# A change to a kernel

A Trainium2 kernel in raw Bass. Each change is traced through the code before it is run; then its result is given, and at the end why.

## The inputs

From the reference program:

~~~python
D_MODEL = 1024
BATCH = 1
SEQ = 128
DEPTH = 2
DEC_BATCH = 1
DEC_SEQ = 128
PAST_LEN = 128
GRID_W = 64
N_BRANCH = 4
BR_W = D_MODEL // N_BRANCH
MLA_HEADS = 4
MLA_NOPE = 64
MLA_ROPE = 32
MLA_QK = MLA_NOPE + MLA_ROPE
MLA_V = BR_W // MLA_HEADS
MLA_Q_LORA = 256
MLA_KV_LORA = 128
SC_W = BR_W
SC_K = 3
NA_HEADS = 4
NA_HD = BR_W // NA_HEADS
NA_W = NA_HEADS * NA_HD
NA_WIN_R = 8
NA_WIN_C = 16
CF_W = BR_W
CF_K = 31
D_FF = 3584
N_EXPERTS = 8
TOP_K = 2
D_FF_E = 3584
N_DENSE = (DEPTH + 1) // 2
N_MOE = DEPTH // 2
ROPE_THETA = 10000.0
EPS = 1e-6
Q_BLOCK = 128
DENSE_SWEEP_KEYS = 2048
_S1 = MLA_Q_LORA
_S2 = _S1 + MLA_KV_LORA + MLA_ROPE
_S3 = _S2 + 3 * SC_W
_S4 = _S3 + 3 * NA_W
_S5 = _S4 + 2 * CF_W
IN_COLS = _S5 + N_BRANCH * D_MODEL
IN_SPLITS = (_S1, _S2, _S3, _S4, _S5)
kernel_name = 'hybrid_diffusion_mla_natten_conv_step'
~~~

The reference program's inputs, by name, type and shape:

~~~text
x_prompt: float32 [1, 128, 1024]
x_sample: float32 [1, 128, 1024]
cache_mla_ckv: float32 [1, 2, 128, 128]
cache_mla_kpe: float32 [1, 2, 128, 32]
cache_na_k: float32 [1, 2, 128, 4, 64]
cache_na_v: float32 [1, 2, 128, 4, 64]
c: float32 [1, 1024]
c_ctx: float32 [1024]
w_ada: float32 [2, 1024, 6144]
b_ada: float32 [2, 6144]
g_norm1: float32 [2, 1024]
w_in: float32 [2, 1024, 6560]
g_qa: float32 [2, 256]
w_uq: float32 [2, 256, 384]
g_kva: float32 [2, 128]
w_ukv: float32 [2, 128, 512]
g_mla_q: float32 [2, 96]
g_mla_k: float32 [2, 96]
sc_w: float32 [2, 3, 256]
g_na_q: float32 [2, 64]
g_na_k: float32 [2, 64]
na_rpb: float32 [2, 4, 15, 31]
cf_w: float32 [2, 31, 256]
cf_b: float32 [2, 256]
cf_ln_g: float32 [2, 256]
cf_ln_b: float32 [2, 256]
w_br: float32 [2, 4, 256, 1024]
w_o: float32 [2, 1024, 1024]
g_norm2: float32 [2, 1024]
w_ff_gate: float32 [1, 1024, 3584]
w_ff_up: float32 [1, 1024, 3584]
w_ff_down: float32 [1, 3584, 1024]
w_router: float32 [1, 1024, 8]
w_e_gate: float32 [1, 8, 1024, 3584]
w_e_up: float32 [1, 8, 1024, 3584]
w_e_down: float32 [1, 8, 3584, 1024]
~~~

## The kernel

This version passes the check below. Parts that the changes do not touch are left out, as marked.

~~~python
import concourse.bass as bass
from concourse import mybir
from contextlib import ExitStack
F32 = mybir.dt.float32
F32R = mybir.dt.float32r
I32 = mybir.dt.int32
ALU = mybir.AluOpType
ACT = mybir.ActivationFunctionType
AX = mybir.AxisListType
P = 128
D = 1024
KT = D // P
# ... lines 13 to 23 left out
CHUNKS = DFF // 512
NEXP = 8
STRIP = 32
# ... lines 27 to 32 left out
TURNED_STRIPS = 3
# ... lines 34 to 40 left out
def strips_of(i):
    return ITEM_STRIPS[i] if isinstance(i, int) and i < NEXP else OVER_STRIPS
# ... lines 43 to 45 left out
def strips_before(i):
    return strips_of(i - 1) if isinstance(i, int) else TURNED_STRIPS
# ... lines 48 to 61 left out
M_TOK, M_SC, M_CF, M_GATE, M_BR, M_O, M_HALVES = 0, 5, 8, 10, 26, 30, 34
# ... lines 63 to 81 left out
def lone_bank(ch):
    return (B_GATE, B_UP, B_LATE, B_LATE_UP)[ch // 2]
def short_bank(ch):
    return (B_GATE, B_UP, B_LATE, B_LATE_UP)[ch % 4] if ch < CHUNKS - 1 else B_LATE
# ... lines 86 to 89 left out
def e_place(j, i):
    if isinstance(i, int) and i == 0:
        return j % FIRST_SLOTS
    return E_RING[(LOADS * (i - 1) + j if isinstance(i, int) else LOADS * (FIXED - 1) + j % LOOP_SLOTS) % E_SLOTS]
# ... lines 94 to 97 left out
    if q == STEPS - 1:
        return ("gate", "up")[r // 4], q, r % 4, None
    if q % 2 == 0:
        return ("up", "gate")[r // 4], q, r % 4, None
    return ("gate", "up")[r % 4 // 2], q, r % 2, r // 4
def split_end(kind, q):
    return max(m for m in range(8 * q, 8 * q + 8) if split_part(m)[0] == kind) + 1
B_GATE, B_UP, B_TURN, B_Y, B_SIDE, B_LAST = 0, 1, 2, 3, 5, 7
B_LATE, B_LATE_UP = B_SIDE, B_SIDE + 1
UP_PARTS = (B_GATE, B_UP, B_LATE)
Y_PARTS = (B_Y, B_Y + 1, B_LAST)
SCATTER_BANKS = (B_Y, B_Y + 1, B_Y, B_Y + 1)
SCATTER_LAST = (B_TURN, B_GATE, B_Y, B_Y + 1)
E_SELECT = 2
MIXER = [("tok", 0, 2), ("na_qk", 0, 2), ("na_v", 0, 1), ("sc", 0, 2), ("sc", 1, 1), ("cf", 0, 2)] \
    + [("gates", c, 2) for c in range(8)] + [("branch", c, 2) for c in range(2)] + [("out", c, 2) for c in range(2)]
ADA_LEAD = (0, 2, 1, 3)
ADA_FIRST = len(ADA_LEAD)
ADA_MIX = {6: 4, 22: 5, 24: 6, 26: 7, 28: 8, 30: 9}
ADA_FF = {0: [(0, 10), (0, 11)]}
for _n, (_k, _c) in enumerate([("gate", 1), ("gate", 2), ("down", 0), ("gate", 3), ("down", 1), ("gate", 4),
# ... lines 119 to 129 left out
def plan_slots():
    slots = []
    for l in range(DEPTH):
# ... lines 133 to 138 left out
        if l == 0:
            for j, (kind, c) in enumerate(FFN):
# ... lines 141 to 149 left out
ADA_UNIT = []
MIX, FF = [[], []], []
for _s, (_kind, _l, _i, _n) in enumerate(SLOTS):
# ... lines 153 to 166 left out
def merged_at(h):
    first = 2 * (h - M_BR) - 2
    return range(max(first, 0), KT if h == M_O - 1 else first + 2)
# ... lines 170 to 172 left out
def build(nc, x_prompt, x_sample, cache_mla_ckv, cache_mla_kpe, cache_na_k, cache_na_v, c, c_ctx,
# ... lines 174 to 177 left out
    with ExitStack() as ctx:
        def sb(name, shape, dt=F32):
            return ctx.enter_context(nc.sbuf_tensor(name, shape, dt))
        def sem(name):
# ... lines 182 to 192 left out
        small = sb("small", [P, 192])
        itab = sb("itab", [1, 2 + ITEMS], I32)
        minus_half = sb("minus_half", [P, 1])
# ... lines 196 to 220 left out
        xe_lo = sb("xe_lo", [P, KT, P], F32R)
        xe_hi = sb("xe_hi", [P, KT, P], F32R)
        ps = ctx.enter_context(nc.psum_tensor("ps", [P, 8, 512], F32))
# ... lines 224 to 258 left out
        xe = KTf[:, 0:KT * P].rearrange("p (k s) -> p k s", k=KT)
# ... lines 260 to 263 left out
        kpc = small[:, 128:160]
# ... lines 265 to 271 left out
        wr = qk[:, 0:64].rearrange("p (k e) -> p k e", k=KT)
# ... lines 273 to 281 left out
        earlier = QTf[:, 256:320].rearrange("p (e f) -> p e f", e=NEXP)
# ... lines 283 to 290 left out
        both = qk[:, 528:528 + 2 * VIRT].rearrange("p (t e) -> p t e", t=2)
# ... lines 292 to 294 left out
        before = big[:, 2048:2048 + 64 * LEVELS * LEVELS].rearrange("p (a e) -> p a e", a=8 * LEVELS)
# ... lines 296 to 302 left out
        raw_landed = [sem(f"raw_landed{i}") for i in range(RAW)]
        e_landed = [sem(f"e_landed{i}") for i in range(E_SLOTS)]
        (hi_piece, lo_piece, piece_used, consts_in, x_in, cond_in, vrow_in, small_in,
# ... lines 306 to 308 left out
         proj_read, pair_sum, merged_f, merged_hi, merged_lo, wo_read) = map(sem, (
# ... lines 310 to 313 left out
             "proj_read pair_sum merged_f merged_hi merged_lo wo_read").split())
        (stats_in, squared, qa_normed, na_ready, hank_in, bias_turned, bias_kept, latent_turned, latent_kept,
# ... lines 316 to 318 left out
         stored) = map(sem, (
             "stats_in squared qa_normed na_ready hank_in bias_turned bias_kept latent_turned latent_kept "
             "qkv_done qkv_kept qk_ready heads_turned heads_kept scores_done max_done exp_done "
             "probs_turned probs_kept o_done o_scaled o_turned o_hi o_lo b_ready b_hi b_lo cf_used "
             "conv_v conv_ready ln_sum ln_sq_done ln_sqsum ln_ms ln_sdone ln_z ln_th ln_o d_hi d_lo "
             "stored").split())
# ... lines 325 to 335 stand in the diff
            if kind == "ada":
                return (8, 512), cols(w_ada, l, 512 * i, 512)
            if kind == "tok":
                return (8, 416), cols(w_in, l, C_QA, 416)
            if kind == "na_qk":
                return (8, 512), cols(w_in, l, C_NA, 512)
# ... lines 342 to 399 left out
        def _(sp):
# ... lines 401 to 403 left out
            for s, (kind, l, i, n) in enumerate(SLOTS):
# ... lines 405 to 425 left out
            def item_loads(e, i):
                for j, (kind, ch) in enumerate(E_LOADS):
# ... lines 428 to 448 left out
                    elif j == RAW + 2:
                        sp.wait_ge(stored, 64 * DEPTH)
                        sp.wait_ge(res_turned, 4)
# ... lines 452 to 462 left out
            for r in range(4):
                half = slice(512 * (r // 2), 512 * (r // 2) + 512)
                sp.wait_ge(out_ready, r + 1)
                sp.dma_start((y_prompt, y_sample)[r % 2][0, :, half], acc[:, r % 2, half]).then_inc(y_stored, 16)
            sp.wait_ge(y_stored, 64)
            sp.wait_ge(stored, 64 * DEPTH)
        @block.gpsimd
        def _(pool):
            pool.memset(cond32[:, :, :], 0.0).then_inc(setup, 1)
            pool.memset(ones[:, :], 1.0).then_inc(setup, 1)
            pool.memset(minus_half[:, :], -0.5).then_inc(setup, 1)
            pool.memset(scpad[:, :, :, :], 0.0).then_inc(setup, 1)
            pool.memset(cfpad[:, :, :, :], 0.0).then_inc(setup, 1)
            def load_vectors(l):
                for src, at, n in ((g_norm1[l], V_N1, 8), (g_norm2[l], V_N2, 8), (g_qa[l], V_QA, 2),
                                   (cf_b[l], V_CFB, 2), (cf_ln_g[l], V_LNG, 2), (cf_ln_b[l], V_LNB, 2)):
                    pool.dma_start(vrow[at:at + n, :], src.rearrange("(k p) -> k p", p=P)).then_inc(vrow_in, 16)
# ... lines 480 to 545 left out
        def _(act):
# ... lines 547 to 550 left out
            def hi(H, c_):
# ... lines 552 to 556 left out
                act.activation(h, part, ACT.Copy).then_inc(hi_piece, 1)
            act.wait_ge(cond_turned, 1)
            act.activation(small[:, 64:80], ps[:, 7, 0:16], ACT.Tanh, scale=0.5).then_inc(cond_th, 1)
            def keep_x():
                for b in range(4):
                    act.wait_ge(x_turned, b + 1)
                    act.activation(flat2(xT[:, 2 * b:2 * b + 2, :]), ps[:, b, :], ACT.Copy).then_inc(x_kept, 1)
# ... lines 564 to 573 left out
            def keep_vectors(m):
                dst, n = (badaT[:, m // 2, :], 48) if m % 2 else (vecT[:, m // 2, :], V_ROWS)
                act.wait_ge(v_turned, m + 1)
                act.activation(dst, ps[:, vector_bank(m), 0:n], ACT.Copy).then_inc(v_kept, 1)
            def keep_ada(a):
# ... lines 579 to 581 left out
                act.activation(ada_row(a), ps[:, ada_bank(a), :], ACT.Copy).then_inc(ada_kept, 1)
# ... lines 583 to 588 left out
            def keep_heads(u, d, first):
                act.wait_ge(heads_turned, 2 * u + (1 if first else 2))
# ... lines 591 to 597 left out
                else:
                    act.activation(KTf[0:d, 1024:1536], ps[0:d, 4, :], ACT.Copy).then_inc(heads_kept, 1)
            def exps(u, scale):
                act.wait_ge(max_done, u + 1)
                for s in range(3):
                    for h in range(HEADS):
# ... lines 604 to 606 left out
                        act.activation(Pr[:, s, h, :], src, ACT.Exp, bias=small[:, 60 + b:61 + b], scale=scale,
                                       accum_out=small[:, 76 + b:77 + b]).then_inc(exp_done, 1)
# ... lines 609 to 617 left out
            def mixer_task(l, h):
# ... lines 619 to 625 left out
                if h == 3:
# ... lines 627 to 632 left out
                    act.activation(ckvT, ps[:, 5, 0:384], ACT.Copy).then_inc(latent_kept, 1)
                if h == 4:
# ... lines 635 to 639 left out
                    for s in range(2):
                        act.activation(KV[:, s, :], ps[:, 4 + s, :], ACT.Copy).then_inc(qkv_kept, 1)
                    act.wait_ge(qkv_kept, 5 * l + 2)
                    act.activation(heads_sq, qk[:, 0:768], ACT.Square).then_inc(squared, 1)
                if h == 5:
                    act.wait_ge(qkv_done, 2 * l + 2)
                    act.activation(KV[:, 2, :], ps[:, 4, :], ACT.Copy).then_inc(qkv_kept, 1)
# ... lines 647 to 665 left out
                if h == 12:
                    keep_probs(2 * l)
                    act.wait_ge(b_ready, l + 1)
                    act.activation(br_hi[:, 2:4, :], bc[:, 0:2, :], ACT.Copy).then_inc(b_hi, 1)
# ... lines 670 to 684 left out
                if h == 24:
# ... lines 686 to 688 left out
                    act.activation(flat2(br_hi[:, 6:8, :]), ln_sq, ACT.Copy, scale=0.5).then_inc(d_hi, 1)
# ... lines 690 to 700 left out
            def ff_task(hh):
                kind, ch = FFN[hh // 2]
                q = hh % 2
                if kind == "gate":
# ... lines 705 to 707 left out
                    act.activation(ff_act[:, q, :], ps[:, q, :], ACT.Silu).then_inc(ff_act_done, 1)
                if kind == "up":
# ... lines 710 to 713 left out
                    act.activation(flat2(br_hi[:, a:a + 2, :]), ff_hid[:, q, :], ACT.Copy)\
# ... lines 715 to 757 left out
            act.activation(small[:, 190:191], minus_half[:, :], ACT.Exp)
            def split_hi(m):
# ... lines 760 to 762 left out
                act.activation(h, part, ACT.Copy).then_inc(hi_piece, 1)
            act.wait_ge(stored, 64 * DEPTH)
            for n, b in enumerate(RES_BANKS):
                t, half = res_part(n)
                dst = gate2[t] if n >= 4 else acc[:, t, :]
                act.wait_ge(res_turned, n + 1)
                act.activation(dst[:, 512 * half:512 * half + 512], ps[:, b, :], ACT.Copy).then_inc(res_kept, 1)
            for m in range(3):
                split_hi(m)
            act.wait_ge(hF_done, 16)
            for n, b in enumerate((0, 2, 1, 3)):
                act.wait_ge(h2_turned, n + 1)
                half = slice(64 * (b % 2), 64 * (b % 2) + 64)
                act.activation(h2tok[:, b // 2, :].rearrange("t (k q) -> t q k", k=KT)[:, half, :],
                               ps[:, 4 + b, :].rearrange("t (q k) -> t q k", k=KT), ACT.Copy)\
# ... lines 778 to 783 stand in the diff
                act.activation(xe[:, :, 0:STRIP * S].rearrange("p (b k) s -> p b k s", b=2),
                               ps[:, B_SIDE:B_SIDE + 2, 0:4 * STRIP * S].rearrange("p b (k s) -> p b k s", k=4),
                               ACT.Copy).then_inc(xe_kept, 1)
            def moved(dst, to, n, src):
                return act.activation(dst[to:to + n, :], src, ACT.Copy)
            def first_expert(more):
                def silu(ch, bank, used):
                    act.wait_ge(piece_used, 2 * HALVES + used)
                    act.activation(e_gates[ch % 2][:, :], ps[:, bank, :], ACT.Silu).then_inc(up_parted, 1)
                def keep_hidden(ch):
                    act.wait_ge(e_turn, ch + 1)
                    act.activation(hidT[:, ch % 2, :, :], ps[:, B_TURN, :].rearrange("p (k s) -> p k s", k=4),
                                   ACT.Copy).then_inc(e_kept, 1)
                for q in range(STEPS):
# ... lines 798 to 805 left out
                    if q == 2:
                        act.wait_ge(selT_t, 1)
                        act.activation(selT[:, :], ps[:, B_LAST, 0:NT], ACT.Copy).then_inc(selT_kept, 1)
# ... lines 809 to 811 left out
                keep_gathered(2, more)
                act.wait_ge(down_done, CHUNKS)
                act.activation(y_tok[:, 0:512], ps[:, B_Y, :], ACT.Copy).then_inc(y_first, 1)
                act.activation(y_tok[:, 512:1024], ps[:, B_Y + 1, :], ACT.Copy).then_inc(y_kept, 1)
            def experts(i, u, more):
                S = strips_of(i)
                rows = STRIP * S
                def silu(ch, bank):
                    act.wait_ge(gate_done, i * CHUNKS + (ch + 1 - CHUNKS))
                    return act.activation(e_gates[ch % 2][0:rows, :], ps[0:rows, bank, :], ACT.Silu)
                def up_moved(n, t):
                    act.wait_ge(part_done, u * (3 * PAIRS + 3) + (3 * n + t + 1))
                    return moved(up_part, STRIP * t, STRIP, ps[rows:P, UP_PARTS[t], :])
                def short_ready(ch):
# ... lines 826 to 829 left out
                    moved(up_part, 0, rows, ps[rows:P, short_bank(ch), :]).then_inc(up_parted, 1)
                def lone_ready(ch):
                    at = 2 * STRIP * (ch % 2)
                    bank = lone_bank(ch)
                    act.wait_ge(gate_done, i * CHUNKS + (ch + 1 - CHUNKS))
                    act.activation(e_gates[ch % 2][0:rows, :], ps[at:at + STRIP, bank, :], ACT.Silu)
# ... lines 836 to 838 left out
                    moved(up_part, 0, rows, ps[at + STRIP:at + 2 * STRIP, bank, :]).then_inc(up_parted, 1)
                def keep_hidden(ch):
                    turned = rows if isinstance(i, int) else STRIP * TURNED_STRIPS
                    act.wait_ge(e_turn, i * CHUNKS + (ch + 1))
                    act.activation(hidT[:, ch % 2, :, 0:turned],
                                   ps[:, B_TURN, 0:4 * turned].rearrange("p (k s) -> p k s", k=4),
                                   ACT.Copy).then_inc(e_kept, 1)
                for p in range(PAIRS):
# ... lines 847 to 862 left out
                    if p == 0:
                        turned = rows if isinstance(i, int) else STRIP * TURNED_STRIPS
                        act.wait_ge(selT_t, i + 1)
                        if not isinstance(i, int) or i:
                            act.wait_ge(sc_fill, i * 4)
                        act.activation(selT[0:turned, :], ps[0:turned, B_LAST, 0:NT], ACT.Copy).then_inc(selT_kept, 1)
# ... lines 869 to 885 left out
                if isinstance(i, int):
                    keep_gathered(i + 2, more)
                else:
                    act.wait_ge(xe_t, i + 2)
                    act.activation(xe[:, :, 0:STRIP * more],
                                   ps[:, B_LATE_UP, :].rearrange("p (k s) -> p k s", k=KT),
                                   ACT.Copy).then_inc(xe_kept, 1)
                act.wait_ge(down_done, i * CHUNKS + CHUNKS)
                act.activation(y_tok[0:rows, 0:512], ps[0:rows, B_Y, :], ACT.Copy).then_inc(y_first, 1)
                if S == 4:
                    act.activation(y_tok[0:rows, 512:1024], ps[0:rows, B_Y + 1, :], ACT.Copy).then_inc(y_kept, 1)
                else:
                    if S == 3:
                        for t in range(3):
                            ins = moved(y_part, STRIP * t, STRIP, ps[rows:P, Y_PARTS[t], :])
                        ins.then_inc(y_parted, 1)
# ... lines 902 to 911 stand in the diff
            act.wait_ge(tab_done, 1)
            n_items = act.value_load(itab[0:1, 0:1], min_val=NEXP, max_val=ITEMS)
            with act.Fori(THREES, n_items - OTHERS) as u:
                experts(u + OTHERS, u, OVER_STRIPS)
        @block.vector
        def _(dve):
# ... lines 918 to 923 left out
            def lo(H, c_):
                part, h, w = piece(H, c_)
                dve.wait_ge(hi_piece, 2 * H + c_ + 1)
                tt(w, part, h.bitcast(F32), ALU.subtract).then_inc(lo_piece, 1)
            dve.wait_ge(cond_th, 1)
            dve.wait_ge(setup, 1)
            link(ts(small[:, 64:80], small[:, 64:80], 0.5, 0.5, ALU.mult, ALU.add))
            tt(cond32[:, :, 0:2], small[:, 64:80].rearrange("p (g k) -> p k g", g=2),
# ... lines 932 to 944 left out
            def norm_scale(n, k, count):
                l, s = divmod(n, 2)
                dve.wait_ge(mod_kept, (k // 2 + 2, 10, 16, 24)[n])
                at = (V_N2 if s else V_N1) + k
                link(stt(scaleT[:, s, k:k + count, :], modT[:, l, 24 * s + 8 + k:24 * s + 8 + k + count, :], 1.0,
                         vecT[:, l, at:at + count].unsqueeze(2).to_broadcast([P, count, 2]), ALU.add, ALU.mult))
# ... lines 951 to 960 left out
            def norm_lo(n, k):
                dve.wait_ge(h_hi, 4 * n + k // 2 + 1)
                tt(hT_lo[:, k:k + 2, :], hF[:, k:k + 2, :], hT_hi[:, k:k + 2, :].bitcast(F32), ALU.subtract)\
# ... lines 964 to 967 left out
            def norm_apply(n, H=None):
                norm_scale(n, 0, KT)
# ... lines 970 to 972 left out
                for k in range(0, KT, 2):
                    if k + 2 < KT:
# ... lines 975 to 983 left out
            def first_norm():
                norm_root_inverse(0)
                for k in range(0, KT, 2):
# ... lines 987 to 1000 left out
            def latents(l):
# ... lines 1002 to 1006 left out
                ts(small[:, 2:4], small[:, 2:4], 1.0 / KVL, EPS, ALU.mult, ALU.add).then_inc(stats_in, 1)
# ... lines 1008 to 1013 left out
            def head_stats(l):
# ... lines 1015 to 1029 left out
                ts(small[:, 8:28], small[:, 8:28], 1.0 / QK, EPS, ALU.mult, ALU.add).then_inc(stats_in, 1)
# ... lines 1031 to 1066 left out
            def na_stats(l):
# ... lines 1068 to 1071 left out
                ts(small[:, 32:48], small[:, 32:48], 1.0 / HD, EPS, ALU.mult, ALU.add).then_inc(stats_in, 1)
# ... lines 1073 to 1082 left out
            def softmax_max(u, scale):
# ... lines 1084 to 1099 left out
                ts(small[:, 68:72], small[:, 96:100], -scale, None, ALU.mult).then_inc(max_done, 1)
# ... lines 1101 to 1138 left out
            def mixer_task(l, h):
# ... lines 1140 to 1225 left out
                if M_BR <= h < M_O:
# ... lines 1227 to 1232 left out
                    for j in merged_at(h):
                        dve.wait_ge(merged_hi, 8 * l + j + 1)
                        stt(hT_lo[:, j, :], gates[:, 0, j, :], 0.5, hT_hi[:, j, :].bitcast(F32), ALU.mult,
                            ALU.subtract).then_inc(merged_lo, 1)
# ... lines 1237 to 1306 left out
            dve.tensor_copy(lg_row[0:NEXP, :], ps[0:NEXP, 0, 0:NT]).then_inc(lg_kept, 1)
            dve.wait_ge(lg_turned, 1)
# ... lines 1309 to 1321 left out
            dve.tensor_reduce(tq[:, 4:6], tmp, AX.X, ALU.add).then_inc(gap_done, 1)
            iota = consts[:, K_IOTA:K_IOTA + P]
            def slots_of(dst, src, q, S, done):
                rows = STRIP * S
# ... lines 1326 to 1328 left out
                ins.then_inc(done, 1)
# ... lines 1330 to 1333 left out
            dve.wait_ge(pair_exp, 1)
# ... lines 1335 to 1391 left out
            def slot_table(values):
                if 0 in values:
                    dve.memset(tab[:, :, :, ITEMS:ITEMS + 1], 0.0)
                for q in values:
# ... lines 1396 to 1400 left out
                    else:
                        link(tt(both[:, :, NEXP:2 * NEXP], vals[:, 0, :, :],
                                cap.unsqueeze(1).to_broadcast([P, 2, NEXP]), ALU.subtract))
# ... lines 1404 to 1409 left out
            def add_scattered(i, done, parts=range(4), banks=SCATTER_BANKS):
                for r in parts:
                    half = slice(512 * (r // 2), 512 * (r // 2) + 512)
                    part = acc[:, r % 2, half]
                    gated = ps[:, banks[r], :]
                    dve.wait_ge(sc_fill, i * 4 + (r + 1))
                    tt(gated, gated, gate2[r % 2][:, half], ALU.mult).then_inc(sc_gated, 1)
                    dve.wait_ge(sc_gated, i * 4 + (r + 1))
                    tt(part, gated, part, ALU.add).then_inc(done, 1)
            def four(a):
                return a.rearrange("r (q k) -> r q k", k=4)
            def experts(i, u, more):
                S = strips_of(i)
                rows = STRIP * S
                prior = None if isinstance(i, int) and i == 0 else i - 1 if isinstance(i, int) else u + (OTHERS - 1)
                if prior is not None:
                    add_scattered(prior, item_added, range(2))
                for ch in range(CHUNKS):
                    dve.wait_ge(up_parted, i * CHUNKS + (ch + 1))
                    final = ch == CHUNKS - 1
                    if S <= 2 or S == 3 and (ch % 2 or final):
                        up = up_part[0:rows, :]
                    else:
                        dve.wait_ge(up_done, i * CHUNKS + (ch + 1 - CHUNKS))
                        up = ps[0:rows, B_LATE_UP if ch % 2 else B_UP, :]
                    if S == 3 and final:
                        dve.wait_ge(up_done, i * CHUNKS + (ch + 1 - CHUNKS))
                        tt(up, ps[0:rows, B_UP, :], up, ALU.add).then_inc(up_sum, 1)
                        dve.wait_ge(up_sum, u + 1)
                    tt(e_hiddens[ch % 2][0:rows, :].rearrange("r (k q) -> r q k", k=4), four(up),
                       four(e_gates[ch % 2][0:rows, :]), ALU.mult).then_inc(e_hid, 1)
                    if ch == 1 and prior is not None:
                        add_scattered(prior, item_added, range(2, 4))
                    if ch == E_SELECT + 1 and more is not None:
                        dve.wait_ge(selT_t, i + 1)
                        if isinstance(i, int) and i == FIXED - 1:
                            dve.memset(selg[:, :, OVER_CAP:STRIP * TURNED_STRIPS], 0.0)
                        select(i + 1, more)
                if S == 3:
                    dve.wait_ge(y_parted, u + 1)
                    tt(y_tok[0:rows, 512:1024], ps[0:rows, B_Y + 1, :], y_part[0:rows, :], ALU.add)\
                        .then_inc(y_kept, 1)
            def split_lo(m):
                _, part, h, w = split_piece(m)
                dve.wait_ge(hi_piece, 2 * HALVES + m + 1)
                tt(w, part, h.bitcast(F32), ALU.subtract).then_inc(lo_piece, 1)
            def first_hidden(ch, used):
                dve.wait_ge(up_parted, ch + 1)
                dve.wait_ge(piece_used, 2 * HALVES + used)
                tt(e_hiddens[ch % 2].rearrange("r (k q) -> r q k", k=4),
                   four(ps[:, B_LATE_UP if ch % 2 else B_UP, :]), four(e_gates[ch % 2]), ALU.mult).then_inc(e_hid, 1)
            def first_expert(more):
                for q in range(STEPS):
# ... lines 1463 to 1466 left out
                    if q == 4:
                        slot_table((0, 1))
                    if q == 5:
                        slot_table((2,))
                        dve.wait_ge(selT_t, 1)
                        select(1, more)
# ... lines 1473 to 1488 stand in the diff
            for i in range(1, FIXED):
                experts(i, threes_before(i), strips_of(i + 1))
            n_items = dve.value_load(itab[0:1, 0:1], min_val=NEXP, max_val=ITEMS)
            with dve.Fori(THREES, n_items - OTHERS) as u:
                experts(u + OTHERS, u, OVER_STRIPS)
            last = dve.value_load(itab[0:1, 1 + ITEMS:2 + ITEMS], min_val=NEXP - 1, max_val=ITEMS - 1)
            add_scattered(last, out_ready, range(4), SCATTER_LAST)
        @block.tensor
        def _(pe):
            mm = pe.matmul
            def mm3(out, a_hi, a_lo, b_hi, b_lo, start, stop, shared=False):
                mm(out, a_hi, b_hi, start=start, stop=False, skip_group_check=shared)
                mm(out, a_hi, b_lo, start=False, stop=False, skip_group_check=shared)
                return mm(out, a_lo, b_hi, start=False, stop=stop, skip_group_check=shared)
# ... lines 1503 to 1506 left out
            def keep_busy(bank, count, at=0):
                for _ in range(count):
                    mm(ps[:, bank, at:at + 256], consts[:, K_UP:K_UP + P], consts[:, K_ID:K_ID + 256], start=True,
                       stop=True)
# ... lines 1511 to 1533 left out
            def ada(a):
# ... lines 1535 to 1552 left out
                for r in range(2):
                    for j in range(4):
                        k = 4 * r + j
                        ins = mm(ps[32 * j:32 * j + 32, bank, :], cond32[:, k, :], raw[:, s % RAW, 512 * k:512 * k + 512],
                                 start=(r == 0), stop=(r == 1))
                ins.then_inc(ada_used, 1)
            def stat(n, pairs=range(4)):
                for p in pairs:
                    pe.wait_ge(sq_done, 4 * n + p + 1)
                    for k in (2 * p, 2 * p + 1):
                        ins = mm(ps[:, 0, 0:NT], ones[:, :], sq[:, k, :], start=(k == 0), stop=(k == KT - 1))
# ... lines 1564 to 1625 left out
            def attention_step(l, h):
# ... lines 1627 to 1653 left out
                if h == 5:
                    pe.wait_ge(qkv_kept, 5 * l + 4)
                    mm(ps[:, 4, :], ckvT[:, 256:384], wukv[:, :], start=True, stop=True).then_inc(qkv_done, 1)
# ... lines 1657 to 1757 left out
            def ff(hh):
# ... lines 1759 to 1765 left out
                if kind == "gate":
                    done = [ADA_UNIT.index(u) for n in ADA_FF if 0 < n < hh for u in ADA_FF[n]]
                    if done:
                        pe.wait_ge(mod_kept, max(done) + 1)
                for c_ in range(2):
                    pe.wait_ge(lo_piece, 2 * FF[hh] + c_ + 1)
                    _, wh, wl = piece(FF[hh], c_)
                    if kind == "down":
                        x = 4 * (ch % 2) + 2 * q + c_
                        first, last = (ch, q, c_) == (0, 0, 0), (ch, q, c_) == (CHUNKS - 1, 1, 1)
# ... lines 1776 to 1781 left out
                    else:
                        bank = 2 * (kind == "up") + q
                        for k in range(KT):
# ... lines 1785 to 1788 left out
                            ins = mm3(ps[:, bank, NT * c_:NT * c_ + NT], wh[:, k, :], wl[:, k, :],
                                      hT_hi[:, k, :], hT_lo[:, k, :], k == 0, k == KT - 1)
# ... lines 1791 to 1807 left out
            keep_busy(2, 4)
            ada(3)
            keep_busy(2, 1)
            turn_ada(3)
            keep_busy(2, 5)
            for H in range(HALVES):
# ... lines 1814 to 1821 left out
                if n:
                    keep_busy(7, 6)
# ... lines 1824 to 1829 left out
            for n, b in enumerate(RES_BANKS):
                t, half = res_part(n)
                if n >= 6:
                    pe.wait_ge(res_kept, RES_BANKS.index(b) + 1)
                for k in range(4 * half, 4 * half + 4):
# ... lines 1835 to 1837 left out
                    else:
                        ins = mm(out, modT[:, 1, 40 + k, t:t + 1].to_broadcast([P, P]), ident, start=True, stop=True)
                ins.then_inc(res_turned, 1)
            pe.wait_ge(router_in, 32)
            for p in range(4):
                pe.wait_ge(hF_done, 12 + p + 1)
                for k in (2 * p, 2 * p + 1):
                    ins = mm(ps[0:NEXP, 0, 0:NT], wr[:, k, :], hF[:, k, :], start=(k == 0), stop=(k == KT - 1))
                if p == 3:
                    ins.then_inc(lg_done, 1)
                if p % 2 == 0:
                    pe.wait_ge(res_kept, 4 if p == 0 else 8)
                for g in range(2):
# ... lines 1851 to 1854 left out
                    if p == 3 and g == 0:
                        pe.wait_ge(lg_kept, 1)
                        for t in range(2):
                            ins = turn(ps[:, 2, 8 * t:8 * t + 8], lg_row[0:NEXP, tok(t)])
                        ins.then_inc(lg_turned, 1)
            keep_busy(1, 3)
            pe.wait_ge(mask_done, 1)
            upper = consts[:, K_UP:K_UP + P]
            mm(ps[:, 1, 0:16], upper, mask.rearrange("p t e -> p (t e)"), start=True, stop=False)
            mm(ps[:, 1, 8:16], ones[:, :], mask[:, 0, :], start=False, stop=True).then_inc(pos_done, 1)
            mm(ps[:, 3, 16:24], ones[:, :], mask[:, 0, :], start=True, stop=False)
            mm(ps[:, 3, 16:24], ones[:, :], mask[:, 1, :], start=False, stop=True).then_inc(counted, 1)
            pe.wait_ge(h2_kept, 4)
            def gather(n, S, turned, first=B_SIDE, per=4):
                rows = STRIP * S
                pe.wait_ge(sel_done, n)
                for k in range(KT):
# ... lines 1872 to 1877 stand in the diff
                    ins = turn(ps[0:STRIP * turned, B_LAST, TOK * t:TOK * t + TOK], selg[:, t, 0:STRIP * turned])
                ins.then_inc(selT_t, 1)
            def strip(bank, t):
                return ps[STRIP * t:STRIP * t + STRIP, bank, :]
            def landed(kind, ch, i, u):
                j, w = e_load(kind, ch, i)
                place = e_place(j, i)
                if isinstance(i, int):
# ... lines 1886 to 1891 left out
            def gate_up(S, q, i, u):
# ... lines 1893 to 1895 left out
                first, last = q % 2 == 0, q % 2 == 1 or single
                k0, depth = (0, KT) if single else (4 * (q % 2), 4)
# ... lines 1898 to 1901 left out
                if S > 2 and q and first:
# ... lines 1903 to 1905 left out
                if S == 4:
                    for n in range(wide):
                        for w, bank, done in ((wg, (B_GATE, B_LATE)[n], gate_done), (wu, (B_UP, B_LATE_UP)[n], up_done)):
                            for k in range(depth):
                                for t in range(4):
                                    ins = mm(strip(bank, t), tokens(k0 + k, t), cols(w, k, n), start=first and k == 0,
                                             stop=last and k == depth - 1)
                            if last:
                                ins.then_inc(done, 1)
                if S == 3 and single:
                    for r in range(12):
                        t, k = divmod(r, 4)
                        ins = mm(strip(UP_PARTS[t], 3), tokens(4 + k, t), wu[:, 4 + k, :], start=(k == 0),
# ... lines 1919 to 1922 left out
                        for t in range(3):
                            ins = mm(strip(bank, t), tokens(k, t), w[:, k, :], start=(k == 0), stop=(k == end))
                        if k == end and r >= 7:
                            ins.then_inc(gate_done if r == 7 else up_done, 1)
                if S == 3 and not single:
                    for r in range(12):
                        n, k = divmod(r, 4)
                        w, half, bank, done = ((wg, 0, B_GATE, gate_done), (wu, 0, B_UP, up_done),
                                               (wg, 1, B_LATE, gate_done))[n]
                        ins = mm(strip(UP_PARTS[n], 3), tokens(k0 + k, n), cols(wu, k, 1), start=first and k == 0,
# ... lines 1933 to 1935 left out
                        for t in range(3):
                            ins = mm(strip(bank, t), tokens(k0 + k, t), cols(w, k, half), start=first and k == 0,
# ... lines 1938 to 1940 left out
                        if last and k == 3:
                            ins.then_inc(done, 1)
                if S == 2:
                    for n in range(wide):
                        bank = short_bank(ch + n)
                        for k in range(depth):
                            for t in range(2):
                                ins = mm(strip(bank, t), tokens(k0 + k, t), cols(wg, k, n), start=first and k == 0,
# ... lines 1949 to 1956 left out
                if S == 1:
                    for k in range(depth):
                        end = last and k == depth - 1
                        for n in range(wide):
                            for w, s, done in ((wg, 2 * n, gate_done), (wu, 2 * n + 1, up_done)):
                                ins = mm(strip(lone_bank(ch), s), tokens(k0 + k, 0), cols(w, k, n),
                                         start=first and k == 0, stop=end)
                                if end:
                                    ins.then_inc(done, 1)
                if not last:
                    ins.then_inc(step_done, 1)
            def split_gate_up(q):
# ... lines 1969 to 1971 left out
                for m in range(8 * q, 8 * q + 8):
# ... lines 1973 to 1975 left out
                    for x in range(2):
# ... lines 1977 to 1982 left out
                        bank = ((B_GATE, B_LATE), (B_UP, B_LATE_UP))[kind == "up"][n]
                        ins = mm3(ps[:, bank, :], xe_hi[:, k, :], xe_lo[:, k, :], wh_x, wl_x, k == 0, k == KT - 1)
                    ins.then_inc(piece_used, 1)
            def turn_hidden(S, ch, i):
                rows = STRIP * (S if isinstance(i, int) else TURNED_STRIPS)
                pe.wait_ge(e_hid, i * CHUNKS + (ch + 1))
                for k in range(4):
                    ins = turn(ps[:, B_TURN, rows * k:rows * k + rows], e_hiddens[ch % 2][0:rows, P * k:P * k + P])
                ins.then_inc(e_turn, 1)
            def down(S, ch, i, u):
                pe.wait_ge(e_kept, i * CHUNKS + (ch + 1))
                wd = landed("down", ch, i, u)
                first, last = ch == 0, ch == CHUNKS - 1
# ... lines 1996 to 1999 left out
                if first and (not isinstance(i, int) or i):
                    pe.wait_ge(item_added, i * 4)
                rounds = max(4, 2 * S)
                for r in range(rounds):
                    if r == rounds - (1 if S <= 2 else 2) and not last:
                        turn_hidden(S, ch + 1, i)
                    if S == 1:
                        for n in range(2):
                            ins = mm(strip(B_Y + n, n), hidden(r, 0), half(r, n), start=first and r == 0,
                                     stop=last and r == 3)
                        continue
                    if S == 2:
                        for t in range(4):
                            ins = mm(strip(B_Y + t // 2, t), hidden(r, t % 2), half(r, t // 2), start=first and r == 0,
# ... lines 2014 to 2016 left out
                    for t in range(S):
                        ins = mm(strip(B_Y + n, t), hidden(k, t), half(k, n), start=first and k == 0,
                                 stop=last and k == (1 if n and S == 3 else 3))
                    if S == 3:
                        t, k = divmod(r, 2)
                        ins = mm(strip(Y_PARTS[t], 3), hidden(2 + k, t), half(2 + k, 1), start=first and k == 0,
                                 stop=last and k == 1)
                ins.then_inc(down_done, 1)
            def scatter(i, S, parts=range(4), banks=SCATTER_LAST):
                rows = STRIP * S
                if 0 in parts:
                    pe.wait_ge(y_first, i + 1)
                    pe.wait_ge(selT_kept, i + 1)
                for r in parts:
                    if r == (2 if banks == SCATTER_LAST else 0):
                        pe.wait_ge(y_kept, i + 1)
                    mm(ps[:, banks[r], :], selT[0:rows, TOK * (r % 2):TOK * (r % 2) + TOK],
                       y_tok[0:rows, 512 * (r // 2):512 * (r // 2) + 512], start=True, stop=True).then_inc(sc_fill, 1)
# ... lines 2035 to 2041 stand in the diff
                        pe.wait_ge(e_hid, i * CHUNKS + 4)
                        gather(i + 2, more, TURNED_STRIPS, B_LATE_UP, KT)
                    gate_up(S, q, i, u)
                    if q == 0 and prior is not None:
                        scatter(prior, strips_before(i), range(2), SCATTER_BANKS)
                    if q == 1:
                        if prior is not None:
                            pe.wait_ge(item_added, i * 4 - 2)
                            scatter(prior, strips_before(i), range(2, 4), SCATTER_BANKS)
                        turn_hidden(S, 0, i)
                    if q > 1:
                        down(S, q - 2, i, u)
                down(S, CHUNKS - 2, i, u)
                if isinstance(i, int):
                    pe.wait_ge(selT_kept, i + 1)
# ... lines 2057 to 2066 stand in the diff
                if q > 1:
                    down(4, q - 2, 0, 0)
            down(4, CHUNKS - 2, 0, 0)
            pe.wait_ge(selT_kept, 1)
            gather(2, strips_of(1), strips_of(1))
            down(4, CHUNKS - 1, 0, 0)
            for i in range(1, FIXED):
                experts(i, threes_before(i), strips_of(i + 1))
# ... lines 2075 to 2078 left out
            scatter(last, TURNED_STRIPS)
# ... lines 2080 to 2084 left out
def shape_constants():
# ... lines 2086 to 2097 left out
    for a, pos in enumerate((n // GRID_W, n % GRID_W)):
# ... lines 2099 to 2109 left out
def kernel(**inputs):
# ... lines 2111 to 2120 left out
    for i, shape in enumerate(_OUTS):
# ... lines 2122 to 2126 left out
~~~

## The check

Each version is built for the chip and then run in the instruction-level simulator with its race detector on. The run must end, and the outputs must be finite and agree with the reference within bounds. A version can fail by a data race, a semaphore race, a deadlock, NaN or inf, wrong values, a read of memory that it has not written, or a refusal by the build. The simulator fills memory that was never written with NaN and refuses most reads of bytes that still belong to an earlier tile. The race detector takes semaphore waits and drains, with what follows from them, as order. Queue order serves between TensorE's matmuls and transposes, except in the row-tile case below; on another engine it does not order a compute instruction's write after an earlier compute instruction's read, whatever the distance. It also counts as data races, when nothing orders them, two engines on one PSUM bank and 32-partition quadrant, reads included; two matmuls from different row tiles of one tiling mode into one bank and quadrant; and two Pool instructions in which different Q7 cores both read or both write the same 16 partitions, the cores being counted from each operand's start partition. A wait on an engine's compute instruction covers its earlier compute instructions. Most reads of SBUF or PSUM bytes last written under another tensor's name are refused, padding included.

## Change 1, to the kernel above

~~~diff
--- before.py
+++ after.py
@@ -325,11 +325,11 @@
         (ff_sum, selg_done, counted, step_done, ff_act_done, ff_hid_done, ff_hi, ff_lo, ff_read, lg_done, h2_turned, h2_kept,
          mask_done, pos_done, tab_done, staged, sel_done, selT_t, selT_kept, xe_t, xe_kept,
          gate_done, up_done, part_done, up_parted, up_sum, e_hid, e_turn, e_kept, down_done, y_parted, y_first, y_kept, sc_fill,
-         res_turned, res_kept, sc_gated, pair_exp, item_added, out_ready, y_stored, lg_kept, lg_turned, gap_done, xe_split) = map(sem, (
+         res_turned, res_kept, sc_gated, pair_exp, item_added, out_ready, y_stored, lg_kept, lg_turned, gap_done, xe_split, xe_half, xe_high) = map(sem, (
              "ff_sum selg_done counted step_done ff_act_done ff_hid_done ff_hi ff_lo ff_read lg_done h2_turned h2_kept "
              "mask_done pos_done tab_done staged sel_done selT_t selT_kept xe_t xe_kept "
              "gate_done up_done part_done up_parted up_sum e_hid e_turn e_kept down_done y_parted y_first y_kept sc_fill "
-             "res_turned res_kept sc_gated pair_exp item_added out_ready y_stored lg_kept lg_turned gap_done xe_split").split())
+             "res_turned res_kept sc_gated pair_exp item_added out_ready y_stored lg_kept lg_turned gap_done xe_split xe_half xe_high").split())
         def cols(w, l, a, n):
             return w[l, :, a:a + n].rearrange("(k p) n -> p k n", p=P)
         def slot_parts(kind, l, i):
@@ -778,6 +778,7 @@
                     .then_inc(h2_kept, 1)
             act.wait_ge(gap_done, 1)
             act.activation(tq[:, 4:6], tq[:, 4:6], ACT.Exp).then_inc(pair_exp, 1)
+            act.activation(small[:, 189:190], minus_half[:, :], ACT.Silu)
             split_hi(3)
             def keep_gathered(n, S):
                 act.wait_ge(xe_t, n)
@@ -902,10 +903,10 @@
                     else:
                         act.activation(y_tok[0:rows, 512:1024], ps[rows:2 * rows, B_Y + 1, :], ACT.Copy)\
                             .then_inc(y_kept, 1)
-            act.wait_ge(xe_t, 1)
-            act.activation(xe_hi[:, :, :].rearrange("p (b k) s -> p b k s", b=2),
-                           ps[:, B_SIDE:B_SIDE + 2, :].rearrange("p b (k s) -> p b k s", k=4),
-                           ACT.Copy).then_inc(xe_kept, 1)
+            for b, done in enumerate((xe_half, xe_t)):
+                act.wait_ge(done, 1)
+                act.activation(xe_hi[:, 4 * b:4 * b + 4, :].rearrange("p k s -> p (k s)"), ps[:, B_SIDE + b, :],
+                               ACT.Copy).then_inc(xe_high, 1)
             first_expert(strips_of(1))
             for i in range(1, FIXED):
                 experts(i, threes_before(i), strips_of(i + 1))
@@ -1473,16 +1474,17 @@
                     for r in range(4, 12 if q < STEPS - 1 else 8):
                         if q % 2 and r == 8:
                             first_hidden(q - 1, 8 * q + 4)
-                        if q % 2 and r == 11:
+                        if q % 2 and r == 9:
                             first_hidden(q, 8 * q + 8)
                         split_lo(8 * q + r)
                 first_hidden(CHUNKS - 1, 8 * STEPS)
-            for m in range(3):
-                split_lo(m)
-            dve.wait_ge(xe_kept, 1)
-            tt(xe_lo[:, :, :].rearrange("p (b k) s -> p b k s", b=2),
-               ps[:, B_SIDE:B_SIDE + 2, :].rearrange("p b (k s) -> p b k s", k=4),
-               xe_hi[:, :, :].bitcast(F32).rearrange("p (b k) s -> p b k s", b=2), ALU.subtract).then_inc(xe_split, 1)
+            split_lo(0)
+            for b in range(2):
+                dve.wait_ge(xe_high, b + 1)
+                tt(xe_lo[:, 4 * b:4 * b + 4, :].rearrange("p k s -> p (k s)"), ps[:, B_SIDE + b, :],
+                   xe_hi[:, 4 * b:4 * b + 4, :].bitcast(F32).rearrange("p k s -> p (k s)"), ALU.subtract)\
+                    .then_inc(xe_split, 1)
+                split_lo(b + 1)
             split_lo(3)
             first_expert(strips_of(1))
             dve.wait_ge(res_kept, 8)
@@ -1872,6 +1874,8 @@
                     for t in range(2):
                         ins = mm(ps[:, first + k // per, rows * (k % per):rows * (k % per) + rows],
                                  h2tok[:, t, P * k:P * k + P], sel[:, t, 0:rows], start=(t == 0), stop=(t == 1))
+                    if isinstance(n, int) and n == 1 and k == 3:
+                        ins.then_inc(xe_half, 1)
                 ins.then_inc(xe_t, 1)
                 pe.wait_ge(selg_done, n)
                 for t in range(2):
@@ -2035,7 +2039,7 @@
             def experts(i, u, more):
                 S = strips_of(i)
                 prior = None if isinstance(i, int) and i == 0 else i - 1 if isinstance(i, int) else u + (OTHERS - 1)
-                pe.wait_ge(xe_kept, i + 1)
+                pe.wait_ge(xe_kept, i)
                 for q in range(STEPS):
                     if q == STEPS - 1 and not isinstance(i, int):
                         pe.wait_ge(selT_kept, i + 1)
@@ -2057,10 +2061,9 @@
                     gather(i + 2, more, more if i < FIXED - 1 else TURNED_STRIPS)
                 down(S, CHUNKS - 1, i, u)
             gather(1, strips_of(0), strips_of(0))
-            keep_busy(2, 4)
-            pe.wait_ge(xe_kept, 1)
-            pe.wait_ge(xe_split, 1)
             for q in range(STEPS):
+                if q < 2:
+                    pe.wait_ge(xe_split, q + 1)
                 split_gate_up(q)
                 if q == 1:
                     turn_hidden(4, 0, 0)
~~~

### Trace

1. The diff in order.
 - The semaphore list gains `xe_half` and `xe_high`, in both the tuple and the string.
 - ACT gains a Silu from `minus_half` into `small[:, 189:190]`, between the pair Exp and `split_hi(3)`.
 - ACT's single copy of banks 5 and 6 into `xe_hi` becomes two copies. The first waits on `xe_half`, the second on `xe_t`, and each increments `xe_high` instead of `xe_kept`.
 - DVE: `first_hidden(q, 8q+8)` moves from r == 11 to r == 9.
 - DVE: the subtraction into `xe_lo` becomes two, each incrementing `xe_split`, interleaved with `split_lo(0..2)`.
 - PE: `gather` increments `xe_half` at n == 1, k == 3.
 - PE: `experts` waits for `xe_kept` at i, not i + 1.
 - PE: `keep_busy(2, 4)` and the `xe_kept` and `xe_split` waits go. `xe_split >= q + 1` comes before steps 0 and 1.

2. Names. Both new names are appended last in tuple and string, after `xe_split`, so no earlier name shifts. The two extra semaphores are small against the 256 on the core, of which some are reserved. The total cannot be formed from the printed lines.

3. The Silu. `small` is 192 columns wide, so column 189 exists. The input `minus_half` is set by Pool's memset, and its [P, 1] shape matches the output. The printed uses of `small` reach column 159 (`kpc`) and column 190 (the existing warming Exp). No printed line reads or writes 189. The result is unused and the operation is legal on ACT. ACT's neighbours are `tq` Exp and `split_hi(3)`, neither touching the column. Nothing printed conflicts.

4. `xe_half` and the first copy. `gather(1, 4, 4)` has rows = 128, first = 5 and per = 4. k = 0..3 write bank 5 at columns 0, 128, 256, 384, and k = 4..7 write bank 6. The k = 3 increment sits on the t = 1 matmul, the last write of bank 5. ACT reads `ps[:, 5, :]` after `xe_half >= 1`, while PE writes bank 6. Those are different banks, so there is no collision. The 512 columns flattened match `xe_hi[:, 0:4, :]`, which is 4 × 128. Could the first copy meet a later writer of bank 5? `split_gate_up(0)` is held by `xe_split >= 1`, which follows `xe_high >= 1`. The first half closes there.

5. Second copy and second subtraction. ACT waits for `xe_t >= 1`, reads bank 6, and increments `xe_high` to 2. DVE waits for `xe_high >= 2`, reads bank 6, and increments `xe_split` to 2. DVE's b = 0 read of bank 5 may overlap ACT's read of bank 6, but the banks differ. DVE order is `split_lo(0)`, tt on bank 5, `split_lo(1)`, tt on bank 6, `split_lo(2)`, `split_lo(3)`.

6. What does PE write after `xe_split >= 1`? In step 0, m runs over 0..7. For q = 0, `split_part` gives `("up", "gate")[r // 4], q, r % 4, None`: pieces 0..3 are "up", pieces 4..7 are "gate". The bank is `((B_GATE, B_LATE), (B_UP, B_LATE_UP))[kind == "up"][n]`, so "up" uses bank 1 for n = 0 and bank 6 for n = 1, because `B_LATE_UP = B_SIDE + 1` = 6.

7. Does step 0 use n = 1? In odd steps the last field is `r // 4`. `first_hidden(q - 1, 8q + 4)` takes chunk q - 1 after four pieces of step q, and `first_hidden(q, 8q + 8)` takes chunk q after all eight. So r // 4 is the chunk half n. With n fixed, an odd step has two pieces per kind and two trips of x: four values of k (4..7). The group is `k == 0` to `k == KT - 1`, so k = 0..3 of both n must be done in the even step: 4 pieces × 2 trips = 8 pairs (k, n) per kind. `gate_up` has the same layout, with `depth` 4 over `wide` halves. The "up" pieces of step 0 therefore do start bank 6.

8. In which piece does it first happen? The even-step tuple carries `None` where the odd one carries the half, and part r % 4 takes four values. This makes the part the k and x the half: m = 0 is k = 0, x = 0 into bank 1, then x = 1 into bank 6 with start. The lines that assign k and n from x (1977 to 1982) are left out. The field layout and the count of step 7 point to that mapping.

9. Is ACT's or DVE's read of bank 6 ordered before that write? PE's printed wait is `xe_split >= 1`. It covers DVE's tt on bank 5, and through it ACT's first copy. It covers neither ACT's second copy, `ps[:, B_SIDE + 1, :]`, nor DVE's second subtraction. A wait for piece 0's low part would reach only `split_lo(0)`, issued before both subtractions. A wait for piece 1 would reach `split_lo(1)`, still before the bank 6 read. Only piece 2's wait would cover the reads, since `split_lo(2)` follows them. PE queue order puts `gather` before the write but says nothing about ACT or DVE. The removed `xe_split >= 1` had covered one tt reading both banks; the new count 1 covers half. The write of bank 6 is therefore unordered with reads of all four quadrants of bank 6 by ACT and DVE. The Trainium skill's PSUM page describes this as a collision of engines on one bank and quadrant, and the overwrite could also spoil `xe_hi[:, 4:8, :]` and `xe_lo[:, 4:8, :]`.

10. Could the removed `keep_busy` have mattered? It wrote bank 2 only; the transposes into `B_LAST` are bank 7. Its four matmuls gave time, not an order. Operand reads: step 0 needs `xe_hi` and `xe_lo` at k = 0..3, ready at count 1, and step 1 needs k = 4..7, ready at count 2. The split is right for the SBUF operands, and the gap is only the bank.

11. `xe_kept` counts. `keep_gathered(2, ...)` in `first_expert` now makes it 1. `experts(1)` waits for 1, and its own `keep_gathered(3, ...)` makes 2 for `experts(2)`. For i = 7 the wait is 7, after increments from gathers 2..8. In the loop, item i waits for i. The counts agree in the printed lines.

12. `first_hidden` at r == 9. Before it, `split_lo(8q + 8)` has been issued. It needs pieces up to 8q + 7 used, whose low parts are already issued. For q = 1: `piece_used` offset 16 needs m = 0..15, and DVE has done m = 16. For q = 5, offset 48 needs m up to 47, and DVE has done 48. DVE owes PE nothing in this wait. ACT's interleaving of `silu` and `split_hi` is left out, but no printed line closes a cycle.

13. Weighing. Counts, shapes and SBUF halves are consistent. The fault is step 0's start of bank 6 after a wait that covers only bank 5. The remaining uncertainty is the hidden x mapping, which the printed tuples strongly suggest. The forecast is a data race on PSUM bank 6 between TensorE and ScalarE or VectorE.

Verdict before the run: it fails with a data race (chance of passing: 12 in 100).

### Result

The version failed with a data race.

~~~text
PsumBankConflict: PSUM bank conflict (core 0): Activation READ(ps) and the earlier PE WRITE(ps) both use PSUM bank 6, partitions 0-31, and nothing orders them: the earlier instruction is PE instruction #5839 and engine Activation is only synchronized with PE instructions through #5831.
Prior Instruction I-11678 :  PE Matmult out=[dt.float32@ps_set+3072:[[4096, 128], [1, 512]]] in=[dt.float32r@whi_set+512:[[4096, 128], [1, 512]], dt.float32r@xe_lo_set:[[1024, 128], [1, 128]]] start_tensor_calc=False stop_tensor_calc=False tile_size=(128, 128) tile_position=(0, 0)  update:S[piece_used]++1
Current Instruction I-2479 : ACT Activation wait:S[xe_t]>=1 out=[dt.float32r@xe_hi_set+512:[[1024, 128], [1, 512]]] in=[dt.float32@ps_set+3072:[[4096, 128], [1, 512]], 0, 1, 0] func=ActivationFunctionType.Copy  update:S[xe_high]++1
~~~

## Trying a fix

Step 9 found it: PE #5839 is piece 0's x = 1 write (`whi_set+512`, bank 6); ACT's `xe_t` copy knows PE only through #5831. Bank 6 must hold the half covered by `xe_split >= 1`; bank 5, first written by gate pieces, can hold the later half.

~~~diff
--- before.py
+++ after.py
@@ -906,5 +906,5 @@
             for b, done in enumerate((xe_half, xe_t)):
                 act.wait_ge(done, 1)
-                act.activation(xe_hi[:, 4 * b:4 * b + 4, :].rearrange("p k s -> p (k s)"), ps[:, B_SIDE + b, :],
+                act.activation(xe_hi[:, 4 * b:4 * b + 4, :].rearrange("p k s -> p (k s)"), ps[:, B_SIDE + 1 - b, :],
                                ACT.Copy).then_inc(xe_high, 1)
             first_expert(strips_of(1))
@@ -1482,5 +1482,5 @@
             for b in range(2):
                 dve.wait_ge(xe_high, b + 1)
-                tt(xe_lo[:, 4 * b:4 * b + 4, :].rearrange("p k s -> p (k s)"), ps[:, B_SIDE + b, :],
+                tt(xe_lo[:, 4 * b:4 * b + 4, :].rearrange("p k s -> p (k s)"), ps[:, B_SIDE + 1 - b, :],
                    xe_hi[:, 4 * b:4 * b + 4, :].bitcast(F32).rearrange("p k s -> p (k s)"), ALU.subtract)\
                     .then_inc(xe_split, 1)
@@ -1868,10 +1868,10 @@
             mm(ps[:, 3, 16:24], ones[:, :], mask[:, 1, :], start=False, stop=True).then_inc(counted, 1)
             pe.wait_ge(h2_kept, 4)
-            def gather(n, S, turned, first=B_SIDE, per=4):
+            def gather(n, S, turned, first=B_SIDE, per=4, step=1):
                 rows = STRIP * S
                 pe.wait_ge(sel_done, n)
                 for k in range(KT):
                     for t in range(2):
-                        ins = mm(ps[:, first + k // per, rows * (k % per):rows * (k % per) + rows],
+                        ins = mm(ps[:, first + step * (k // per), rows * (k % per):rows * (k % per) + rows],
                                  h2tok[:, t, P * k:P * k + P], sel[:, t, 0:rows], start=(t == 0), stop=(t == 1))
                     if isinstance(n, int) and n == 1 and k == 3:
@@ -2061,5 +2061,5 @@
                     gather(i + 2, more, more if i < FIXED - 1 else TURNED_STRIPS)
                 down(S, CHUNKS - 1, i, u)
-            gather(1, strips_of(0), strips_of(0))
+            gather(1, strips_of(0), strips_of(0), B_SIDE + 1, step=-1)
             for q in range(STEPS):
                 if q < 2:
~~~

`xe_split >= 1` now orders both bank 6 reads before piece 0. Gate pieces start at m = 4; their low parts come from `split_lo(4)`, after both subtractions, so the likely left-out `lo_piece` wait orders the bank 5 reads. Counts, shapes and space stay. The risks are that left-out wait and a second fault hidden behind the first, such as `first_hidden` at r == 9 or the `xe_kept` counts. Passing is more likely than not. Chance of passing: 81 in 100.

The patched version passed the check.

The run confirms the bank exchange in the simulator; the patched version was not run on a chip. The patch cures the fault and keeps the early start on half the data. The message shows the second 512 columns and bank 6 for the k = 0 write, and the printed tuples let only gate pieces write bank 5 in step 0. The order on bank 5 rests on a `lo_piece` wait in left-out lines. No run tested a hunk alone.

## Why change 1 failed

The deciding rule is that engines must be kept apart by PSUM bank and quadrant. It is in the message and in the Trainium skill's PSUM page, where such overlap raises an error and mostly returns wrong data. Before the change, `xe_kept >= 1` and a single `xe_split >= 1` stood before every step, each following an instruction that read both banks. On a chip the same overlap could give that error and wrong values (not run).

The trace in hindsight. The forecast was right. Step 9 decided it: count 1 "covers neither ACT's second copy" nor DVE's second subtraction. Steps 7 and 8 inferred the mapping of x from the tuples, with the assigning lines left out, and the message's operands fit it. Step 9 also noted that piece 2's wait would cover the reads; the patch relies on a wait of that kind, left out of the print, for bank 5. Step 13 left the reader open between ScalarE and VectorE; the message names Activation. Step 12 rests partly on left-out ACT lines. The patched version keeps the edits of steps 11 and 12 and passes, which settles that doubt for the simulator.

To carry over. When a semaphore wait is split so that a consumer starts after half of the data, check which PSUM banks its first step writes as well as which operands it reads: each read or write of those banks by another engine, in the same 32-partition quadrants, must be ordered with the first step's write, by the lower count or by some other wait.
